# A change to a kernel

A Trainium2 kernel in raw Bass. Each change is traced through the code before it is run; then its result is given, and at the end why.

## The inputs

From the reference program:

~~~python
D_MODEL = 2048
BATCH = 1
SEQ = 256
DEPTH = 1
GRID_W = 64
CTX_LEN = 256
MIX_WIDTH = D_MODEL
DA_HEADS = 8
DA_QK_DIM = 64
DA_V_DIM = 2 * DA_QK_DIM
DA_WIDTH = DA_HEADS * DA_V_DIM
NA_HEADS = 8
NA_HEAD_DIM = 128
NA_WIDTH = NA_HEADS * NA_HEAD_DIM
NA_WIN_ROWS = 8
NA_WIN_COLS = 16
Q_BLOCK = 128
ROPE_BASE = 10000.0
NORM_EPS = 1e-6
SUBLN_EPS = 1e-5
IN_COLS = 4 * DA_WIDTH + 4 * NA_WIDTH
NA_OFF = 4 * DA_WIDTH
CHUNK = 64
D_MIX = D_MODEL
D_CONV = D_MIX // 2
D_MLSTM = D_MIX - D_CONV
CONV_K = 3
M_HEADS = 8
M_HEAD_DIM = D_MLSTM // M_HEADS
D_IN = 3 * D_CONV + 4 * D_MLSTM + 2 * M_HEADS
PEER_HEADS = 8
N_KEYS = 128
N_EXPERTS = N_KEYS * N_KEYS
PEER_TOPK = 16
PEER_QDIM = 256
PEER_HALF = PEER_QDIM // 2
PEER_BLOCK = 128
ALPHA = (2 * DEPTH) ** 0.25
BETA = (8 * DEPTH) ** -0.25
LN_EPS = 1e-5
_drawn_inputs = setup_inputs
def setup_inputs(seed=0):
    out = dict(first_inputs(seed))
    for name, value in second_inputs(seed + 1).items():
        if name != "x":
            out[name + "_2"] = value
    return out
def setup_inputs(seed=0):
    import zlib
    import numpy as np
    out = dict(_drawn_inputs(seed))
    spreads = {}
    factors = {'norm_g': 8.0,
     'b_mod': 3.572,
     'lam_q1': 8.0,
     'lam_k1': 8.0,
     'lam_q2': 3.851,
     'lam_k2': 8.0,
     'subln_g': 8.0,
     'rpb': 8.0,
     'ln_in_b_2': 4.67,
     'conv_b_2': 8.0,
     'mh_norm_g_2': 5.159,
     'ln1_b_2': 5.065,
     'ln2_b_2': 5.616}
    for name, (base, spread) in spreads.items():
        noise = np.random.default_rng([zlib.crc32(name.encode()), seed]).standard_normal(out[name].shape)
        drawn = base * np.exp(spread * noise) if base else spread * noise
        out[name] = __import__('jax').numpy.asarray(drawn.astype(out[name].dtype))
    for name, factor in factors.items():
        out[name] = (out[name] * factor).astype(out[name].dtype)
    return out
~~~

## The kernel

This version passes the check below. Parts that the changes do not touch are left out, as marked.

~~~python
import concourse.bass as bass
from concourse import mybir
from contextlib import ExitStack, contextmanager
T = 256
D = 2048
P = 128
KT = D // P
TT = T // P
WA = 1024
HEADS = 8
SLAB = 1024
LAMBDA_INIT = 0.2
MASKED = -1e30
ALPHA = 2 ** 0.25
N_KEYS = 128
TOPK = 16
N_MOD, N_WIN_A, N_WIN_B, N_OUT, N_WIN2, N_OUT2, N_WQ, N_U, N_V = 96, 64, 64, 32, 112, 32, 32, 256, 256
NRAW = 4
# ... lines 19 to 23 left out
def loop(eng, count, step=1):
    with eng.Fori(0, count // step) as i:
        yield i * step if step > 1 else i
def peer_block_kernel(nc, io):
    F, R = mybir.dt.float32, mybir.dt.float32r
# ... lines 29 to 37 left out
    def sem(name):
        used.append(nc.alloc_semaphore(name=name))
        return used[-1]
# ... lines 41 to 51 left out
    with ctx:
# ... lines 53 to 55 left out
        w_hi = [keep(f"w_hi{i}", [P, SLAB], R) for i in range(2)]
        w_lo = [keep(f"w_lo{i}", [P, SLAB], R) for i in range(2)]
        raw_ready = [lasting_sem(f"raw_ready{i}") for i in range(NRAW)]
        hi_ready = lasting_sem("hi_ready")
        lo_ready = lasting_sem("lo_ready")
        multiplied = lasting_sem("multiplied")
        HALVES = [slice(0, SLAB // 2), slice(SLAB // 2, SLAB)]
        def halves(reg, m):
            return 2 * m if reg is None else reg * 2 + 2 * m
        def past(reg, n, scale=1):
            return n if reg is None else (reg if scale == 1 else reg * scale) + n
        def pairs(eng, before, body, items=2 * HEADS):
# ... lines 68 to 74 left out
        def wait_multiplied(eng, reg, n):
            eng.wait_ge(multiplied, halves(reg, n) + 4)
# ... lines 77 to 97 left out
        def round_slab(act, reg, m):
            raw_wait(act, (reg, m))
            for x, half in enumerate(HALVES):
                act.wait_ge(multiplied, halves(reg, m) + (x + 1))
                act.activation(w_hi[m % 2][:, half], raw[:, m % NRAW, half], ACT.Copy).then_inc(hi_ready, 1)
        def split_slab(dve, reg, m):
            for x, half in enumerate(HALVES):
                dve.wait_ge(hi_ready, halves(reg, m) + (x + 1))
                dve.tensor_tensor(w_lo[m % 2][:, half], raw[:, m % NRAW, half], w_hi[m % 2][:, half].bitcast(F),
                                  ALU.subtract).then_inc(lo_ready, 1)
# ... lines 108 to 113 left out
        def feature_slab(pe, out, reg, m, half, x_hi, x_lo, cols):
            for k in range(8):
# ... lines 116 to 118 left out
                kk = 8 * half + k
                last = mm3(pe, out, (w_hi[m % 2][:, c], w_lo[m % 2][:, c]),
                           (x_hi[:, kk, cols], x_lo[:, kk, cols]), kk == 0, kk == KT - 1)
                if k % 4 == 3:
                    last.then_inc(multiplied, 1)
        def token_slab(pe, outs, reg, m, g, x_hi, x_lo):
            for k in range(2):
                pe.wait_ge(lo_ready, halves(reg, m) + (k + 1))
                c = slice(k * 512, (k + 1) * 512)
                kk = 2 * g + k
# ... lines 129 to 132 left out
                last.then_inc(multiplied, 1)
        PS = ctx.enter_context(nc.psum_tensor("PS", [P, 8, 512], F))
# ... lines 135 to 149 left out
        def chain(eng, name):
            if name not in chains:
                chains[name] = [sem(name), 0]
# ... lines 153 to 184 left out
        def transposed_round(act, done, dst_hi, rounded, banks=(0, 1)):
            for b in range(KT // 2):
                act.wait_ge(done, b + 1)
                act.activation(dst_hi[:, 2 * b:2 * b + 2, :], PS[:, banks[b % 2], :], ACT.Copy).then_inc(rounded, 1)
# ... lines 189 to 196 left out
        def norm_stats(dve, step, y, t, asked):
# ... lines 198 to 201 left out
            dve.tensor_scalar(mv[:, t, 2:3], mv[:, t, 1:2], 1e-5, None, ALU.add).then_inc(asked, 1)
# ... lines 203 to 207 left out
        with ExitStack() as first:
# ... lines 209 to 222 left out
            with ExitStack() as ph:
# ... lines 224 to 238 left out
                x_in = [sem(f"x_in{i}") for i in range(4)]
                c_in = sem("c_in")
                exp_c, silu_c, cc_round, cc_split, sq, rms_asked, rms_given, normed = (
                    sem(n) for n in ("exp_c", "silu_c", "cc_round", "cc_split", "sq", "rms_asked", "rms_given", "normed"))
                tr, tr_out, row_free, row_in, mod_tr, mod_out, lam_asked, lam_given, affine, x_round = (
                    sem(n) for n in ("tr", "tr_out", "row_free", "row_in", "mod_tr", "mod_out", "lam_asked", "lam_given",
                                     "affine", "x_round"))
                tr_outv = sem("tr_outv")
                with stage() as blk:
# ... lines 248 to 264 left out
                    def _(act):
# ... lines 266 to 271 left out
                        act.activation(cc_hi[:, :, :], cc[:, :, :, :].rearrange("p k w c -> p k (w c)"), ACT.Copy).then_inc(cc_round, 1)
                        round_slab(act, None, 0)
                        def copy_row(reg, tile):
                            wait_multiplied(act, None if reg is None else reg * 16, 8 * tile + 8)
                            act.wait_ge(row_free, tile + 1 if reg is None else reg * 2 + (tile + 1))
                            act.activation(mod_row[:, tile % 2, :], PS[:, 6 + tile % 2, :], ACT.Copy).then_inc(row_in, 1)
                        act.sem_inc(row_free, 2)
# ... lines 279 to 291 left out
                        for k in range(0, KT, 2):
                            act.wait_ge(tr, k + 1)
                            act.activation(xT[:, k, :], PS[:, k % 4, :], ACT.Copy).then_inc(tr_out, 1)
# ... lines 295 to 301 left out
                        with loop(act, 2) as q:
                            def upper(k):
                                act.wait_ge(affine, q * 8 + (k + 1))
                                act.activation(x_hi[:, q * 8 + k, :], xT[:, q * 8 + k, :], ACT.Copy).then_inc(x_round, 1)
# ... lines 306 to 313 left out
                    def _(dve):
# ... lines 315 to 350 left out
                        dve.tensor_reduce(lam[:, 0:2], lamp[:, :, :], X, ALU.add).then_inc(lam_asked, 1)
# ... lines 352 to 366 left out
                        with loop(dve, 2) as q:
                            for g in range(16):
                                split_slab(dve, q * 16, 64 + g + 1)
                                if g % 2:
                                    k = g // 2
                                    kk = q * 8 + k
                                    for w in range(2):
                                        part = xT[:, kk, w * T:(w + 1) * T]
# ... lines 375 to 380 left out
                    def _(pe):
                        pe.sem_inc(multiplied, 4)
                        pe.wait_ge(cc_split, 1)
                        def mod_pair(reg, pair):
                            for u in range(2):
# ... lines 386 to 388 left out
                                for g in range(8):
                                    m = 8 * tile + g
                                    for k in range(2):
                                        pe.wait_ge(lo_ready, halves(None if reg is None else reg * 16, m) + (k + 1))
                                        c = slice(k * 512, (k + 1) * 512)
                                        kk = 2 * g + k
                                        mm3(pe, PS[:, 6 + u, :], (cc_hi[:, kk, :], cc_lo[:, kk, :]),
                                            (w_hi[m % 2][:, c], w_lo[m % 2][:, c]), kk == 0, kk == KT - 1).then_inc(multiplied, 1)
                        def mod_transposes(reg, pair):
                            for u in range(2):
# ... lines 399 to 406 left out
                                pe.sem_inc(row_free, 1)
# ... lines 408 to 421 left out
            def project(half_name, q_sb, k_sb, v_sb, g_sb, rope, nxt, ph, more_loads):
                n = half_name
                m0 = base[n]
                src = src_a if n == "a" else src_b
                acc_free, copied, permuted, perm_free = (sem(f"{x}_{n}") for x in ("acc_free", "copied", "permuted", "perm_free"))
                staged = buf(f"staged_{n}", [P, 2, T], F, ph)
                roped = buf(f"roped_{n}", [P, 2, 2, T], F, ph)
                with stage() as blk:
# ... lines 430 to 438 left out
                    def _(act):
                        act.sem_inc(acc_free, 2)
                        for part, dst, width in ((0, q_sb, T), (1, k_sb, 2 * T)):
                            m1 = m0 + 16 * part
                            with loop(act, HEADS, 2) as j:
                                for u in range(2):
# ... lines 445 to 447 left out
                                    if not rope:
                                        act.activation(dst[:, j + u, :], PS[:, u, 0:width], ACT.Copy).then_inc(acc_free, 1)
                                        continue
                                    act.wait_ge(perm_free, j + (8 * part + u + 1))
                                    if part:
                                        act.activation(dst[:, j + u, T:2 * T], PS[:, u, T:2 * T], ACT.Copy)
                                    act.activation(staged[:, u, :], PS[:, u, 0:T], ACT.Copy).then_inc(acc_free, 1)
# ... lines 455 to 465 left out
                    def _(dve):
                        if rope:
                            dve.sem_inc(perm_free, 2)
                        step = chain(dve, f"dve_{n}")
                        rotated = sem(f"rotated_{n}")
                        for part, dst in ((0, q_sb), (1, k_sb)):
                            m1 = m0 + 16 * part
                            with loop(dve, HEADS, 2) as j:
                                for s in range(4):
                                    split_slab(dve, j * 2, m1 + s + 1)
                                for u in range(2 if rope else 0):
                                    dve.wait_ge(permuted, j + (8 * part + u + 1))
                                    dve.tensor_tensor(roped[:, u, 0, :], staged[:, u, :], cos_t, ALU.mult)
                                    dve.tensor_tensor(roped[:, u, 1, :], PS[:, 2 + u, 0:T], sin_t, ALU.mult).then_inc(rotated, 1)
                                    dve.wait_ge(rotated, j + (8 * part + u + 1))
# ... lines 481 to 485 left out
                    def _(pe):
                        for part, cols in ((0, slice(0, T)), (1, slice(0, 2 * T))):
                            m1 = m0 + 16 * part
                            with loop(pe, HEADS, 2) as j:
                                for u in range(2):
                                    pe.wait_ge(acc_free, j + (8 * part + u + 1))
                                    for half in range(2):
                                        feature_slab(pe, PS[:, u, cols], j * 2, m1 + 2 * u + half, half, x_hi, x_lo, cols)
                                for u in range(2 if rope else 0):
                                    pe.wait_ge(acc_free, j + (8 * part + u + 3))
                                    pe.matmul(PS[:, 2 + u, 0:T], perm, staged[:, u, :], start=True, stop=True)\
                                      .then_inc(permuted, 1)
                        for part, nt in ((2, 4), (3, 2)):
                            for c in range(2):
                                m1 = m0 + 16 * part + 8 * c
                                if part == 2 and c == 1:
                                    pe.wait_ge(acc_free, 18)
# ... lines 503 to 509 left out
            def attend_a(q_sb, k_sb, v_sb, g_sb, ph):
# ... lines 511 to 521 left out
                (head_in, scores, mx, nm, exps, recips, recl, p1s, attn, attnT, attnT_sb, pv, o_out, o_squared, sub_g_in,
                 weighted, mean, root, root_r) = (
                    sem("a_" + x) for x in names)
                blank = sem("a_blank")
                with stage() as blk:
# ... lines 527 to 549 left out
                    def _(pe):
# ... lines 551 to 561 left out
                        def start():
                            pe.sem_inc(o_out, 2)
# ... lines 564 to 583 left out
                    def _(dve):
# ... lines 585 to 590 left out
                        def weigh(reg, e):
# ... lines 592 to 599 left out
                            dve.scalar_tensor_tensor(at_[:, t, :], pr[t][:, 0, :], sm[:, t, 6:7], pr[t][:, 1, :],
                                                     ALU.mult, ALU.add).then_inc(attn, 1)
# ... lines 602 to 613 left out
                        part = (1.0 - LAMBDA_INIT) ** 2
# ... lines 615 to 626 left out
                    def _(act):
# ... lines 628 to 634 left out
                        def item(reg, e):
                            t = e % 2
                            act.wait_ge(attnT, past(reg, e + 1, 2))
                            act.activation(atT[:, t, :], PS[:, 4 + t, :], ACT.Copy).then_inc(attnT_sb, 1)
# ... lines 639 to 644 left out
                            act.activation(o_a[:, t, feats], PS[:, 6 + t, 0:P], ACT.Copy).then_inc(o_out, 1)
                            if reg is not None or e + 2 < 2 * HEADS:
                                exponentials(reg, e + 2)
                        def start():
                            exponentials(None, 0)
                            exponentials(None, 1)
                            act.sem_inc(o_squared, 1)
# ... lines 652 to 654 left out
            def attend_b(q_sb, k_sb, v_sb, g_sb, bias, ph):
# ... lines 656 to 661 left out
                head_in, scores, biased, mx, exps, recips, attnT, attnT_sb, pv, o_out = (
                    sem("b_" + x) for x in names)
                scale = float(P) ** -0.5
                with stage() as blk:
# ... lines 666 to 677 left out
                    def _(pe):
# ... lines 679 to 686 left out
                        def start():
                            pe.sem_inc(o_out, 2)
# ... lines 689 to 731 left out
                    def _(act):
# ... lines 733 to 738 left out
                        def item(reg, e):
                            t = e % 2
                            act.wait_ge(attnT, past(reg, e + 1, 2))
                            act.activation(atT[:, t, :], PS[:, 4 + t, :], ACT.Copy).then_inc(attnT_sb, 1)
# ... lines 743 to 754 left out
            for n in ("a", "b"):
                with ExitStack() as ph:
# ... lines 757 to 761 left out
                    if n == "b":
                        bias = buf("bias", [P, TT, HEADS, T], F, ph)
                        bias_in = sem("bias_in")
# ... lines 765 to 787 left out
            with ExitStack() as ph:
# ... lines 789 to 795 left out
                tr, rnd, cp, diag_made, gate_mm, gate_out, xin, gated, resid, squared, asked, given, prod = (
                    sem(x + "_1") for x in ("tr", "rnd", "cp", "diag_made", "gate_mm", "gate_out", "xin", "gated", "resid",
                                            "squared", "asked", "given", "prod"))
                m0 = base["out"]
                with stage() as blk:
# ... lines 801 to 812 left out
                    def _(pe):
                        both = [o_a, o_b]
                        for b in range(KT // 2):
                            if b >= 2:
                                pe.wait_ge(cp, b - 1)
                            for k in range(2):
                                for t in range(TT):
                                    kk = 2 * b + k
# ... lines 821 to 837 left out
                    def _(act):
                        for b in range(KT // 2):
                            act.wait_ge(tr, b + 1)
                            act.activation(oc_hi[:, 2 * b:2 * b + 2, :], PS[:, b % 2, :].rearrange("p (k t) -> p k t", k=2),
                                           ACT.Copy).then_inc(rnd, 1)
                        for q in range(4):
                            act.wait_ge(gate_mm, 4 * q + 4)
                            act.activation(gate_b[:, q * 512:(q + 1) * 512], PS[:, 2 + q % 2, :], ACT.Copy).then_inc(gate_out, 1)
# ... lines 846 to 861 left out
                    def _(dve):
# ... lines 863 to 873 left out
                        dve.sem_inc(gated, 2)
                        dve.wait_ge(gate_out, 4)
                        dve.wait_ge(xin, 64)
                        with loop(dve, 4, 2) as c:
                            for u in range(2):
                                for g in range(8):
                                    split_slab(dve, c * 8, m0 + 8 * u + g + 1)
                                wait_multiplied(dve, c * 8, m0 + 8 * u + 8)
# ... lines 882 to 891 left out
                        def mean_square(t):
                            dve.wait_ge(squared, t + 1)
                            dve.tensor_scalar(mv[:, t, 2:3], mv[:, t, 5:6], 1.0 / D, 1e-6, ALU.mult, ALU.add).then_inc(asked, 1)
# ... lines 895 to 919 left out
        with ExitStack() as ph:
            h_hi = buf2("h_hi", [P, KT, T], R, ph)
            h_lo = buf2("h_lo", [P, KT, T], R, ph)
# ... lines 923 to 930 left out
            tr, rnd, cp, par_in, wg_round, wg_split, gates_done, zeroed, c_copied, conv, conv_free, acc_free, vo_free = (
                sem(x + "_2") for x in ("tr", "rnd", "cp", "par_in", "wg_round", "wg_split", "gates_done", "zeroed", "c_copied",
                                        "conv", "conv_free", "acc_free", "vo_free"))
            m0 = base["in2"]
            with stage() as blk:
# ... lines 936 to 948 left out
                def _(pe):
# ... lines 950 to 958 left out
                    with loop(pe, 2 * HEADS, 2) as j:
                        for u in range(2):
                            pe.wait_ge(acc_free, j + (u + 1))
                            for half in range(2):
                                feature_slab(pe, PS[:, 6 + u, 0:T], j * 2, m0 + 48 + 2 * u + half, half, h_hi, h_lo, slice(0, T))
                    pe.wait_ge(acc_free, 2 * HEADS + 1)
# ... lines 965 to 985 left out
                def _(act):
                    transposed_round(act, tr, h_hi, rnd, banks=(6, 7))
                    act.sem_inc(acc_free, 2)
                    act.wait_ge(par_in, 48)
                    act.activation(wg_hi[:, :, :], wg[:, :, :], ACT.Copy).then_inc(wg_round, 1)
                    with loop(act, HEADS, 2) as j:
                        for u in range(2):
                            for s in range(6):
                                round_slab(act, j * 6, m0 + 6 * u + s + 1)
                            wait_multiplied(act, j * 6, m0 + 6 * u + 4)
                            act.wait_ge(conv_free, j * 3 + (3 * u + 3))
                            act.activation(c_sb[:, u, :], PS[:, 3 * u + 1, 0:T], ACT.Copy).then_inc(c_copied, 1)
                    for part, dst in ((0, q2), (1, k2)):
                        with loop(act, HEADS, 2) as j:
                            for u in range(2):
                                for s in range(2):
                                    round_slab(act, j * 2, m0 + 48 + 16 * part + 2 * u + s + 1)
                                wait_multiplied(act, j * 2, m0 + 48 + 16 * part + 2 * u + 2)
                                act.activation(dst[:, j + u, :], PS[:, 6 + u, 0:T], ACT.Copy).then_inc(acc_free, 1)
# ... lines 1005 to 1019 left out
                def _(dve):
# ... lines 1021 to 1024 left out
                    dve.sem_inc(conv_free, 6)
                    dve.wait_ge(zeroed, 1)
                    split_slab(dve, None, m0 + 1)
                    with loop(dve, HEADS, 2) as j:
                        for u in range(2):
# ... lines 1030 to 1032 left out
                            wait_multiplied(dve, j * 6, m0 + 6 * u + 6)
# ... lines 1034 to 1039 left out
                            dve.tensor_scalar(y, z[:, u, 2:T + 2], tap(2), tap(3), ALU.mult, ALU.add).then_inc(conv, 1)
                            dve.wait_ge(conv, j * 6 + (n + 2))
                            dve.scalar_tensor_tensor(y, z[:, u, 1:T + 1], tap(1), y, ALU.mult, ALU.add).then_inc(conv, 1)
                            dve.wait_ge(conv, j * 6 + (n + 3))
                            dve.scalar_tensor_tensor(y, z[:, u, 0:T], tap(0), y, ALU.mult, ALU.add).then_inc(conv, 1)
# ... lines 1045 to 1065 left out
        with ExitStack() as ph:
# ... lines 1067 to 1080 left out
            (g_abs, g_exp, g_ln, g_dve, g_tr, g_rows, g_b, g_em, g_trb, g_col, par_in, head_in, scores, tri, exps, wts, nums,
             num_sb, dens, hms, o_gate, centred, asked, given, ymr, tr, rnd, cp, neg_made) = (
                sem(x + "_3") for x in ("g_abs", "g_exp", "g_ln", "g_dve", "g_tr", "g_rows", "g_b", "g_em", "g_trb", "g_col",
# ... lines 1084 to 1086 left out
            with stage() as blk:
# ... lines 1088 to 1105 left out
                def _(act):
# ... lines 1107 to 1112 left out
                    act.activation(row[:, 0:2, :], PS[0:HEADS, 7, :].rearrange("p (a t) -> p a t", a=2), ACT.Copy).then_inc(g_rows, 1)
# ... lines 1114 to 1116 left out
                    act.activation(colb[:, :, :, :].rearrange("p t a h -> p (t a h)"), PS[:, 7, 0:32], ACT.Copy).then_inc(g_col, 1)
# ... lines 1118 to 1126 left out
                    def item(reg, e):
                        w = e % 2
                        act.wait_ge(nums, past(reg, e + 1))
                        act.activation(num[:, w, :, :], PS[:, 4 + w, 0:2 * (P + 1)].rearrange("p (t e) -> p t e", t=2),
                                       ACT.Copy).then_inc(num_sb, 1)
# ... lines 1132 to 1139 left out
                    for b in range(4):
                        act.wait_ge(tr, b + 1)
                        act.activation(mix_hi[:, 8 + 2 * b:10 + 2 * b, :], PS[:, b % 2, :].rearrange("p (k t) -> p k t", k=2),
                                       ACT.Copy).then_inc(rnd, 1)
                @blk.tensor
                def _(pe):
# ... lines 1146 to 1177 left out
                    def start():
                        pe.sem_inc(hms, 2)
# ... lines 1180 to 1192 left out
                def _(dve):
# ... lines 1194 to 1208 left out
                    dve.tensor_tensor(row[:, 6, :], row[:, 4, :], row[:, 2, :], ALU.add).then_inc(g_b, 1)
# ... lines 1210 to 1215 left out
                    def mask(reg, e):
# ... lines 1217 to 1219 left out
                        dve.tensor_tensor(ee[:, w, 2, :], PS[:, 2 + w, P:T], tri_m, ALU.add).then_inc(tri, 1)
# ... lines 1221 to 1257 left out
                    dve.tensor_scalar(hv[:, :, 2], hv[:, :, 1], 1e-5, None, ALU.add).then_inc(asked, 1)
# ... lines 1259 to 1275 left out
        with ExitStack() as ph:
            par = [buf2(f"parb{i}", [P, D], F, ph) for i in range(2)]
            par_in, acc_free, resid, asked, given, ready = (
                sem(x + "_4") for x in ("par_in", "acc_free", "resid", "asked", "given", "ready"))
            m0 = base["out2"]
            with stage() as blk:
# ... lines 1282 to 1293 left out
                def _(pe):
                    with loop(pe, 4, 2) as c:
                        for u in range(2):
                            pe.wait_ge(acc_free, c + (u + 1))
# ... lines 1298 to 1308 left out
                def _(dve):
                    step = chain(dve, "dve_out2")
                    dve.sem_inc(acc_free, 2)
                    with loop(dve, 4, 2) as c:
                        for u in range(2):
                            for g in range(8):
                                split_slab(dve, c * 8, m0 + 8 * u + g + 1)
                            wait_multiplied(dve, c * 8, m0 + 8 * u + 8)
                            for t in range(TT):
                                hh = h_buf[:, t, ds(c * 512 + u * 512, 512)]
                                i = dve.scalar_tensor_tensor(hh, hh, ALPHA, PS[:, 2 * u + t, :], ALU.mult, ALU.add)
                            i.then_inc(acc_free, 1)
                    dve.wait_ge(acc_free, 6)
                    dve.wait_ge(par_in, 32)
                    for t in range(TT):
                        norm_stats(dve, step, h_buf, t, asked)
                    for t in range(TT):
                        norm_apply(dve, step, h_buf, t, given, 0, par[0], par[1]).then_inc(ready, 1)
        second.close()
        top = ExitStack()
# ... lines 1329 to 1341 stand in the diff
            dve.wait_ge(tk, count)
            carry(dve)
            for t in range(TT):
                if k == 0:
                    i = dve.max(t8[:, t, 0:8], src[t])
                elif k == 1:
                    dve.max_index(i8[:, t, 0:8], t8[:, t, 0:8], src[t])
                    i = dve.match_replace(rest[:, t, 0:n], t8[:, t, 0:8], src[t], -3.0e38)
                elif k == 2:
                    i = dve.max(t8[:, t, 8:16], rest[:, t, 0:n])
# ... lines 1352 to 1354 left out
        with ExitStack() as ph:
            sv = nc.alloc_sbuf_tensor_at("sv", [P, TT, 2 * HEADS, TOPK], F, offset=pick_at)
            wj_at = nc.sbuf_base
            si = buf3("si", [P, TT, 2 * HEADS, TOPK], F, ph)
            spot = buf3("spot", [P, TT, HEADS, TOPK], U32, ph)
# ... lines 1360 to 1362 left out
            gs = buf3("gs", [P, TT, HEADS, 2], F, ph)
            eid = nc.alloc_sbuf_tensor_at("eid", [P, TT, 2, HEADS, TOPK], F, offset=pick_at + 3 * 2 * T * 4)
            place = buf3("place", [P, TT], F, ph)
            t8 = buf3("t8", [P, TT, TOPK], F, ph)
            i8 = buf3("i8", [P, TT, TOPK], U32, ph)
            eq = nc.alloc_sbuf_tensor_at("eq", [P, TT, 2, 256], F, offset=pick_at + 2 * T * 4)
            rest, cand = eq[:, :, 0, :], eq[:, :, 1, :]
            abu = buf3("abu", [P, TT, 2, TOPK], U32, ph)
            abf = buf3("abf", [P, TT, 2, TOPK], F, ph)
            keys = nc.alloc_sbuf_tensor_at("keys", [P, 2 * HEADS, N_KEYS], F, offset=wt_at)
            qp = nc.alloc_sbuf_tensor_at("qp", [P, 2, T], F, offset=wt_at + 2 * HEADS * N_KEYS * 4)
            tr, rnd, cp, keys_in, q_free, s_done, s_free, tk_q = (
                sem(x + "_5") for x in ("tr", "rnd", "cp", "keys_in", "q_free", "s_done", "s_free", "tk_q"))
            q0 = base["wq"]
            tk, sh, g_exp, g_ready, scattered, acc_free = (
                sem(x + "_u") for x in ("tk", "sh", "g_exp", "g_ready", "scattered", "acc_free"))
            g_in = [sem(f"g_in{i}") for i in range(GB)]
            weighed, wj_round, wj_split, late_in, asked, given, ready, out_done = (
# ... lines 1381 to 1391 stand in the diff
                    sp.dma_start(keys[:, :, :], io["keys"]).then_inc(keys_in, 16)
                    load_slabs(sp, src_wq, base["wq"], NRAW, N_WQ)
                    load_slabs(sp, src_u, base["u"], 0, NRAW)
                    load_slabs(sp, src_u, base["u"], NRAW, N_U)
                    load_slabs(sp, src_v, base["v"], 0, NRAW)
                    load_slabs(sp, src_v, base["v"], NRAW, N_V)
                    for t in range(TT):
                        sp.wait_ge(ready, t + 1)
                        sp.dma_start(io["out"][t * P:(t + 1) * P, :], hb[:, t, :]).then_inc(out_done, 16)
                    sp.wait_ge(out_done, 32)
                @blk.gpsimd
                def _(pool):
                    clear_last_stage(pool)
                    pool.wait_ge(g_blanked, 16)
                    for h in range(HEADS):
                        pool.wait_ge(g_ready, h // GH + 1)
                        for k in range(TOPK):
                            for t in range(TT):
                                pool.indirect_dma_start(g_dram, bass.IndirectOffsetOnAxis(spot[:, t, h, k:k + 1], 0),
                                                        gt[:, t, h, k:k + 1], None, compute_op=ALU.add).then_inc(scattered, 16)
# ... lines 1412 to 1418 stand in the diff
                        pool.tensor_tensor(two, two, pick[:, b, :].rearrange("p (j t) -> p j t", j=2), ALU.mult)\
                            .then_inc(weighed, 2)
                    def fetch(reg, n):
# ... lines 1422 to 1427 stand in the diff
                        weigh(None, n)
                        pool.wait_ge(weighed, n + 2)
                        fetch(None, n + 2 * GB)
                    wait_multiplied(pool, None, v0)
                    pool.wait_ge(h_stored, 16)
                    pool.dma_start(hb[:, :, :], h_dram).then_inc(late_in, 16)
                    for i, name in enumerate(("ln2_g", "ln2_b")):
                        pool.dma_start(par[i][:, :], bcast(io[name])).then_inc(late_in, 16)
                    with loop(pool, N_KEYS - 4 * GB, 2 * GB) as j:
                        for n in range(2 * GB, 4 * GB, 2):
                            weigh(j, n)
                            pool.wait_ge(weighed, j + (n + 2))
                            fetch(j, n + 2 * GB)
                    for n in range(N_KEYS - 2 * GB, N_KEYS, 2):
                        weigh(None, n)
                @blk.tensor
                def _(pe):
                    transpose_in(pe, h_buf, None, cp, tr, banks=(0, 1))
                    pe.wait_ge(cp, 8)
                    def query(reg, n):
                        r2 = None if reg is None else reg * 2
# ... lines 1449 to 1451 left out
                    def score(reg, n):
                        pe.wait_ge(q_free, n + 3 if reg is None else reg + (n + 3))
                        pe.wait_ge(s_free, n + 1 if reg is None else reg + (n + 1))
                        for t in range(TT):
                            last = pe.matmul(PS[:, 4 + n % 2, t * N_KEYS:(t + 1) * N_KEYS], qp[:, n % 2, t * P:(t + 1) * P],
# ... lines 1457 to 1459 left out
                    query(None, 1)
                    pe.wait_ge(keys_in, 16)
                    score(None, 0)
                    with loop(pe, 2 * HEADS - 2, 2) as j:
                        for u in range(2):
                            query(j, 2 + u)
                            score(j, 1 + u)
                    score(None, 2 * HEADS - 1)
                    def experts(reg, j):
                        pe.wait_ge(acc_free, j + 1 if reg is None else reg + (j + 1))
# ... lines 1470 to 1478 stand in the diff
                        for c in range(2):
                            pe.wait_ge(lo_ready, halves(None if j is None else j * 2, m) + (c + 1))
                            col = slice(c * 512, (c + 1) * 512)
                            for t in range(TT):
                                tok = slice(t * P, (t + 1) * P)
                                last = mm3(pe, PS[:, 4 * t + 2 * a + c, :], (wj_hi[n % 2][:, tok], wj_lo[n % 2][:, tok]),
                                           (w_hi[m % 2][:, col], w_lo[m % 2][:, col]), first, last_one)
                            last.then_inc(multiplied, 1)
                    expert_slab(None, v0, 0, 0, True, False)
                    pe.wait_ge(acc_free, N_KEYS + 2)
# ... lines 1489 to 1491 left out
                    with loop(pe, N_KEYS - 4, 2) as j:
# ... lines 1493 to 1498 left out
                def split_weights(act, dve, j, u):
                    n = u if j is None else j + u
                    if act is not None:
                        act.wait_ge(weighed, n // 2 * 2 + 2 if j is None else j + 2)
                        wait_multiplied(act, None if j is None else j * 2, v0 - 4 + 2 * u + 2)
                        act.activation(wj_hi[u % 2][:, :], wt[:, n, :], ACT.Copy).then_inc(wj_round, 1)
# ... lines 1505 to 1509 left out
                def _(act):
                    transposed_round(act, tr, h_hi, rnd, banks=(0, 1))
                    act.sem_inc(q_free, 2)
                    with loop(act, 2 * HEADS, 2) as j:
                        for u in range(2):
# ... lines 1515 to 1517 left out
                            act.activation(qp[:, u, :], PS[:, 2 + u, 0:T], ACT.Copy).then_inc(q_free, 1)
                    def experts(reg, j):
                        r2 = None if reg is None else reg * 2
                        for s in range(2):
                            round_slab(act, r2, m0 + 2 * j + s + 1)
                        wait_multiplied(act, r2, m0 + 2 * j + 2)
                        act.activation(wt[:, j if reg is None else reg + j, :], PS[:, 6 + j % 2, 0:T], ACT.Gelu).then_inc(acc_free, 1)
                    def gate_exp(b):
                        act.wait_ge(sh, GH * (b + 1))
                        heads = slice(GH * b, GH * (b + 1))
                        act.activation(gt[:, :, heads, :], gt[:, :, heads, :], ACT.Exp).then_inc(g_exp, 1)
                        act.preload_act_table(ACT.Gelu)
                    def walk(first, last):
                        with loop(act, last - first, 2) as j:
                            for u in range(2):
                                experts(j, first + u)
                    act.preload_act_table(ACT.Gelu)
                    act.sem_inc(acc_free, 2)
                    walk(0, J1 // 2 + 2)
# ... lines 1537 to 1543 stand in the diff
                            for s in range(2):
                                if not (last and u == 1 and s == 1):
                                    round_slab(act, None if j is None else j * 2, v0 + 2 * u + s + 1)
                    with loop(act, N_KEYS - 2, 2) as j:
                        pair(j, False)
                    for u in range(2):
                        split_weights(act, None, None, N_KEYS - 2 + u)
                        for s in range(2 - u):
                            round_slab(act, None, v0 + 2 * (N_KEYS - 2 + u) + s + 1)
                    for t in range(TT):
# ... lines 1554 to 1556 left out
                def _(dve):
                    transposed_split(dve, h_hi, h_lo, rnd, cp, banks=(0, 1))
                    dve.sem_inc(s_free, 2)
                    dve.sem_inc(tk_q, 1)
# ... lines 1561 to 1563 left out
                    def rank(reg, n):
                        r2 = None if reg is None else reg * 2
# ... lines 1566 to 1573 left out
                        dve.sem_inc(s_free, 1)
# ... lines 1575 to 1641 left out
                    def finish(b):
# ... lines 1643 to 1649 left out
                        for t in range(TT):
                            dve.tensor_scalar(row(spot, t), row(eid[:, :, 0], t), float(T), place[:, t:t + 1], ALU.mult, ALU.add)
                        dve.wait_ge(g_exp, b + 1)
                        step(dve.tensor_reduce(gs[:, :, heads, 0], gt[:, :, heads, :], X, ALU.add))
# ... lines 1654 to 1656 left out
                                                  gs[:, t, heads, 1:2].broadcast_to([P, GH, TOPK]), ALU.mult)
                        i.then_inc(g_ready, 1)
                    step(dve.tensor_tensor(eq[:, 0, 0, 0:P], ident, cst[:, C_IOTA:C_IOTA + P], ALU.mult))
                    step(dve.tensor_reduce(place[:, 0:1], eq[:, 0, 0, 0:P], X, ALU.add))
                    step(dve.tensor_scalar(place[:, 1:2], place[:, 0:1], float(P), None, ALU.add))
                    dve.sem_inc(tk, 1)
                    with loop(dve, GH + 1) as h:
                        picks(h, 0)
                    finish(0)
                    with loop(dve, GH - 1) as h:
# ... lines 1667 to 1675 stand in the diff
                            for s in range(2):
                                split_slab(dve, j * 2, v0 + 2 * u + s + 1)
                    for u in range(2):
                        split_weights(None, dve, None, N_KEYS - 2 + u)
                        for s in range(2 - u):
                            split_slab(dve, None, v0 + 2 * (N_KEYS - 2 + u) + s + 1)
                    dve.wait_ge(late_in, 48)
                    wait_multiplied(dve, None, v0 + N_V)
                    for t in range(TT):
                        for c in range(4):
                            hh = hb[:, t, c * 512:(c + 1) * 512]
                            i = dve.scalar_tensor_tensor(hh, hh, ALPHA, PS[:, 4 * t + c, :], ALU.mult, ALU.add)
# ... lines 1688 to 1727 left out
def lay_out(i):
# ... lines 1729 to 1732 left out
    half = lambda o: np.concatenate([feature_slabs(w_in[:, o:o + 2 * WA]), token_slabs(w_in[:, o + 2 * WA:o + 4 * WA])])
# ... lines 1734 to 1770 left out
~~~

## The check

Each version is built for the chip and then run in the instruction-level simulator with its race detector on. The run must end, and the outputs must be finite and agree with the reference within bounds. A version can fail by a data race, a semaphore race, a deadlock, NaN or inf, wrong values, a read of memory that it has not written, or a refusal by the build. The simulator fills memory that was never written with NaN and refuses most reads of bytes that still belong to an earlier tile.

## Change 1, to the kernel above

~~~diff
--- before.py
+++ after.py
@@ -1329,13 +1329,13 @@
         ctx.enter_context(top)
         def buf3(name, shape, dt=F, where=top):
             return where.enter_context(nc.sbuf_tensor(name, shape, dt))
-        GB = 4
+        GB = 2
         pick_at = nc.sbuf_base
-        pick = buf3("pick", [P, GB, 2 * T])
+        pick = buf3("pick", [P, 4, 2 * T])
         hT = top.enter_context(ExitStack())
         h_hi_at = nc.sbuf_base
-        h_hi = buf3("h2_hi", [P, KT, T], R, hT)
-        h_lo = buf3("h2_lo", [P, KT, T], R, hT)
+        h_both = buf3("h2", [P, KT, 2, T], R, hT)
+        h_hi, h_lo = h_both[:, :, 0, :], h_both[:, :, 1, :]
         wt_at = nc.sbuf_base
         wt = buf3("wt", [P, N_KEYS, T])
         def top_step(dve, k, src, n, tk, count):
@@ -1381,11 +1381,14 @@
                 sem(x + "_6") for x in ("weighed", "wj_round", "wj_split", "late_in", "asked", "given", "ready", "out_done"))
             hb = nc.alloc_sbuf_tensor_at("hb", [P, TT, D], F, offset=h_hi_at)
             par = [nc.alloc_sbuf_tensor_at(f"parc{i}", [P, D], F, offset=h_hi_at + (TT + i) * D * 4) for i in range(2)]
+            low_out, gelued = (sem(x + "_u") for x in ("low_out", "gelued"))
+            part = pick[:, GB:2 * GB, :].rearrange("p a (b t) -> p (a b) t", b=2)
             m0 = base["u"]
             v0 = base["v"]
             HEAD_SLABS = 8
             GH = HEADS // 2
             J1 = HEADS * HEAD_SLABS // 2
+            JW = J1 + 2
             with stage() as blk:
                 @blk.sync
                 def _(sp):
@@ -1412,7 +1415,7 @@
                         pool.wait_ge(scattered, 16 * TT * TOPK * (h + 1))
                     def weigh(reg, n):
                         b = n // 2 % GB
-                        pool.wait_ge(acc_free, past(reg, n + 4))
+                        pool.wait_ge(gelued, max(JW, n + 2) if reg is None else reg + (n + 2))
                         wait_multiplied(pool, None if reg is None else reg * 2, v0 + 2 * n - 16)
                         pool.wait_ge(g_in[b], past(reg, 16 * (n // (2 * GB) + 1), 2))
                         two = wt[:, n:n + 2, :] if reg is None else wt[:, ds(reg + n, 2), :]
@@ -1422,6 +1425,7 @@
                         two = g_by_row[:, n:n + 2, :] if reg is None else g_by_row[:, ds(reg + n, 2), :]
                         pool.dma_start(pick[:, n // 2 % GB, :].rearrange("p (j t) -> p j t", j=2), two)\
                             .then_inc(g_in[n // 2 % GB], 16)
+                    pool.wait_ge(acc_free, JW + 2)
                     for n in range(0, 2 * GB, 2):
                         fetch(None, n)
                     for n in range(0, 2 * GB, 2):
@@ -1470,9 +1474,28 @@
                         r2 = None if reg is None else reg * 2
                         for half in range(2):
                             feature_slab(pe, PS[:, 6 + j % 2, 0:T], r2, m0 + 2 * j + half, half, h_hi, h_lo, slice(0, T))
-                    with loop(pe, N_KEYS, 2) as j:
+                    def experts_wide(reg, j):
+                        pe.wait_ge(acc_free, past(reg, j + 1))
+                        r2 = None if reg is None else reg * 2
+                        for half in range(2):
+                            m = m0 + 2 * j + half
+                            for k in range(8):
+                                if k % 4 == 0:
+                                    pe.wait_ge(lo_ready, halves(r2, m) + (k // 4 + 1))
+                                c = slice(k * P, (k + 1) * P)
+                                kk = 8 * half + k
+                                pe.matmul(PS[:, 6 + j % 2, :], w_hi[m % 2][:, c], h_both[:, kk, :, :].rearrange("p a t -> p (a t)"),
+                                          start=(kk == 0), stop=False)
+                                last = pe.matmul(PS[:, 6 + j % 2, 0:T], w_lo[m % 2][:, c], h_hi[:, kk, :],
+                                                 start=False, stop=(kk == KT - 1))
+                                if k % 4 == 3:
+                                    last.then_inc(multiplied, 1)
+                    with loop(pe, JW, 2) as j:
                         for u in range(2):
                             experts(j, u)
+                    with loop(pe, N_KEYS - JW, 2) as j:
+                        for u in range(2):
+                            experts_wide(j, JW + u)
                     def expert_slab(j, m, n, a, first, last_one):
                         if a == 0:
                             pe.wait_ge(wj_split, past(j, n + 1))
@@ -1537,7 +1560,26 @@
                     gate_exp(0)
                     walk(J1 // 2 + 2, J1 + 2)
                     gate_exp(1)
-                    walk(J1 + 2, N_KEYS)
+                    def wide(reg, j):
+                        r2 = None if reg is None else reg * 2
+                        for s in range(2):
+                            round_slab(act, r2, m0 + 2 * j + s + 1)
+                        wait_multiplied(act, r2, m0 + 2 * j + 2)
+                        act.wait_ge(acc_free, past(reg, j + 1))
+                        act.activation(part[:, j % 2, :], PS[:, 6 + j % 2, T:2 * T], ACT.Copy).then_inc(low_out, 1)
+                    def gelu(reg, j):
+                        act.wait_ge(acc_free, past(reg, j + 3))
+                        act.activation(wt[:, past(reg, j), :], part[:, 2 + j % 2, :], ACT.Gelu).then_inc(gelued, 1)
+                    act.sem_inc(gelued, JW)
+                    act.wait_ge(g_ready, 2)
+                    wide(None, JW)
+                    wide(None, JW + 1)
+                    gelu(None, JW)
+                    with loop(act, N_KEYS - JW - 2, 2) as j:
+                        for u in range(2):
+                            wide(j, JW + 2 + u)
+                            gelu(j, JW + 1 + u)
+                    gelu(None, N_KEYS - 1)
                     def pair(j, last):
                         for u in range(2):
                             split_weights(act, None, j, u)
@@ -1667,9 +1709,15 @@
                         picks(h, GH + 1)
                     dve.wait_ge(tk, HEADS * per + 1)
                     finish(1)
-                    with loop(dve, N_U - HEADS * HEAD_SLABS - 4, NRAW) as i:
-                        for s in range(NRAW):
-                            split_slab(dve, i, m0 + HEADS * HEAD_SLABS + 4 + s + 1)
+                    def add_low(reg, j):
+                        dve.wait_ge(low_out, past(reg, j - JW + 1))
+                        dve.wait_ge(gelued, past(reg, j - 1))
+                        dve.tensor_tensor(part[:, 2 + j % 2, :], PS[:, 6 + j % 2, 0:T], part[:, j % 2, :], ALU.add).then_inc(acc_free, 1)
+                    with loop(dve, N_KEYS - JW, 2) as j:
+                        for u in range(2):
+                            for s in range(2):
+                                split_slab(dve, j * 2, m0 + 2 * (JW + u) + s + 1)
+                            add_low(j, JW + u)
                     with loop(dve, N_KEYS - 2, 2) as j:
                         for u in range(2):
                             split_weights(None, dve, j, u)
~~~

### Trace

1. Hunks in order.
 - `GB` goes 4→2, while `pick` stays `[P, 4, 2T]`, so 8192 bytes as before.
 - `h_hi` and `h_lo` become interleaved views of one `h2` tensor. The total is still 32768 bytes.
 - New semaphores `low_out` and `gelued`; `part` views `pick` slots 2 and 3; `JW` = 34.
 - Pool's `weigh` waits on `gelued` instead of `acc_free`, and a wait for `acc_free` 36 precedes the first fetch.
 - PE does j = 0..33 as before and j = 34..127 through `experts_wide`, banks 6 and 7, 512 columns.
 - ACT gets `wide` and `gelu`.
 - DVE gets `add_low` between the splits.

2. Layout of `pick`. `sv` covers bytes 0..2047 from `pick_at`, `eq` 2048..6143, `eid` 6144..8191. `part[:,0:2]` is 4096..6143 and `part[:,2:4]` is 6144..8191. Could ACT overwrite `eq` or `eid` while ranking still uses them? The first write into `part` follows `act.wait_ge(g_ready, 2)`, and that increment sits on the last instruction of `finish(1)`. DVE writes `part[:,2:4]` after its own `finish(1)`. Pool's fetches use slots 0 and 1 and come after `pool.wait_ge(g_ready, ...)` for heads 4..7. These are closed.

3. Operands of `experts_wide`. `h_both[:, kk, :, :]` flattened is 512 contiguous fp32, exactly one 2 KiB bank, within the Trainium skill's PSUM rule of one bank per matmul output. `start=(kk == 0)` appears on the first wide matmul only. It clears the bank's bits and sets all 512 columns, so the narrow matmul into `0:T` adds. Columns 0..255 collect hi·hi + lo·hi, and columns 256..511 collect hi·lo. Their sum is the three-term product. `add_low` takes one PSUM and one SBUF input, which DVE may do. The strided `h_hi` keeps the shape `[P, KT, T]` for its writers.

4. Counts of `acc_free`: ACT gives 2 plus 34 Gelus = 36, then DVE gives 94, ending at 130.
 - `add_low(j)` brings it to j+3, which is what `gelu(j)` waits for.
 - PE for j waits j+1, so `add_low(j-2)` has freed the same bank. For j = 34 the value 35 means the Gelu of 32 is done.
 - `wide(j)` waits j+1 before overwriting `part[j%2]`, last read by `add_low(j-2)`.
 - The final `pe.wait_ge(acc_free, N_KEYS + 2)` asks for 130 and gets it.

5. `gelued`: `act.sem_inc(gelued, JW)` can fire before the earlier Gelus finish. Does Pool then read unfinished `wt`? The new `pool.wait_ge(acc_free, JW + 2)` needs all 36 ACT increments. DVE's first increment comes only after `low_out` 1, from a later ACT instruction, so it cannot stand in for a missing one. `gelu(j)` gives j+1, and `weigh(n)` waits n+2, covering rows n and n+1. `add_low(j)` waits j-1, which is `gelu(j-2)`. No hole here.

6. Deadlock over the wide part.
 - `wide(34)` rounds slabs 69 and 70. DVE splits 69 and 70, then waits `low_out` 1.
 - PE finishes 68 and 69, ACT copies, and `add_low(34)` raises `acc_free` to 37.
 - DVE splits 71 and 72; `wide(35)` completes; `gelu(34)` sees 37.
 - `wide(36)` rounds 73 and 74, PE passes 37, and DVE has done `add_low(35)`.
 - The middle repeats this. At the end j = 126, 127 round and split up to slab 256 = `v0`. ACT's loop covers `wide` 36..127 and `gelu` 35..126, then `gelu(127)`.
 DVE's splits total 188, as before, so the chain advances.

7. PSUM conflicts: ACT reads bank 6+j%2 after `wait_multiplied`; DVE reads it after `low_out`. PE is then in the other bank, or stopped on `acc_free`. No two engines meet in one bank.

8. Now the fetch ring with `GB = 2`. Slot b is `n // 2 % GB`, and each fetch adds 16 to `g_in[b]`. The Pool loop is `loop(pool, N_KEYS - 4 * GB, 2 * GB)`, so j = 0, 4, 8, ..., 116, with n = 4 and 6. The wait in `weigh` is `past(reg, 16 * (n // (2 * GB) + 1), 2)`, and `past` gives `reg * scale + n`, hence 2j + 32. Does that follow the ring?

9. Slot 0 by hand. Prologue fetches 0 and 4 give 16, then 32.
 - j = 0: `weigh` of row 4 waits 32, correct; fetch 8 leads to 48.
 - j = 4: row 8 needs 48, the wait asks 40. If the increment arrives whole, 40 still means 48. Fetch 12 leads to 64.
 - j = 8: row 12 needs 64, the wait asks 48, which the fetch of row 8 already reached.
 - j = 60: needs 272, asks 152.
 - j = 116: needs 496, asks 264.
 The old step of 8 rows per 16 counts matched the scale 2; a step of 4 rows needs 4 per row. The literal 2 is unchanged context. Slot 1 has the same figures.

10. Might another wait cover it? Between `fetch(j, n + 4)` and the next `weigh` of that slot, Pool waits on `gelued`, on `multiplied`, on `weighed` and on the other slot's `g_in`. None of them depends on the fetch's DMA. The Trainium skill's DMA page says data has landed only at the full completion count, and issue from Pool's own queue orders nothing for a later read. So at j = 8 `tensor_tensor` reads `pick[:, 0, :]` while the DMA that writes it is unordered. The tail waits, 16·32 = 512 for n = 124, are right but come too late.

11. Opposite direction: the fetch into a slot follows `pool.wait_ge(weighed, ...)`, so it does not overwrite a live read. The remaining fault is the read after the DMA write.

12. Weighing. Steps 2 to 7 show the wide accumulation consistent. The ring wait is short from j = 4 on and plainly stale from j = 8, on every schedule, since no edge orders the DMA before the read. Old gate values could also give wrong numbers, but the race detector should report the unordered pair on `pick` first. Forecast: a data race between Pool's gate fetch and its multiply.

Verdict before the run: it fails with a data race (chance of passing: 4 in 100).

### Result

The version failed with a semaphore race.

~~~text
SemaphoreRace: Pool (I-13992) waits for semaphore $113 g_in0 >= 40, which can be met part-way through Pool (I-11570) (incremented it to 48): on hardware the wait may pass before all of it has landed.
~~~

## Trying a fix

Steps 8 to 10 found this fault. Pool's wait `g_in0 >= 40` is the j = 4 case, and 48 is the ring's count there. The scale must follow the ring: 16 counts per `2 * GB` rows, so 4 per row.

~~~diff
--- before.py
+++ after.py
@@ -1418,5 +1418,5 @@
                         pool.wait_ge(gelued, max(JW, n + 2) if reg is None else reg + (n + 2))
                         wait_multiplied(pool, None if reg is None else reg * 2, v0 + 2 * n - 16)
-                        pool.wait_ge(g_in[b], past(reg, 16 * (n // (2 * GB) + 1), 2))
+                        pool.wait_ge(g_in[b], past(reg, 16 * (n // (2 * GB) + 1), 16 // (2 * GB)))
                         two = wt[:, n:n + 2, :] if reg is None else wt[:, ds(reg + n, 2), :]
                         pool.tensor_tensor(two, two, pick[:, b, :].rearrange("p (j t) -> p j t", j=2), ALU.mult)\
~~~

With scale 4 the loop waits run 32, 48 and so on to 496 for both slots, and the tail asks 512, which is the number the fetches deliver. Each slot has one fetch in flight, so every wait is for a full count. No count exceeds its producer, so no new deadlock arises. The risk is a second fault hidden in the wide part, around `gelued`, `acc_free` or the reuse of `pick`; steps 2 to 7 make that unlikely. Chance of passing: 84 in 100.

The patched version passed the check.

The run confirms that a scale of 4 removes the semaphore race and that no second fault shows in the wide part; the patched version was not run on a chip. The patch cures the fault: each `g_in` wait now asks for the full count of the fetch that it needs. It gives up nothing of the change, since that fetch must land before the multiply anyway. The printed lines show no other place to mend.

## Why change 1 failed

The Trainium skill's DMA page decides the case: a DMA's semaphore counts engines that finish independently, and only the full increment means that all data landed. Before the change `GB = 4` protected the line, because 16 counts per 8 rows is the literal 2. With the smaller ring and the old literal, a chip could multiply by stale gate values (not run).

The trace in hindsight. Steps 8 and 9 found the wrong scale. Step 9 then passed over the first short wait with "If the increment arrives whole, 40 still means 48". That assumption was never checked: the count climbs as separate engines finish, so the wait can be met with half of the fetch's increments in. That is the listed semaphore race, one trip before the wait that is short by a whole DMA.

Step 12 put the unordered read of `pick` first and forecast a data race, although the partial wait at j = 4 stands earlier in Pool's program and is just as certain. The failure was forecast rightly and its kind was not. Steps 10 and 11 hold; the later stale reads are the same fault, and the scale in the patched version removes them too.

Steps 2 to 7 named no second fault, and the patched version keeps all that code.

To carry over. When a ring's slot count changes, recompute every wait's coefficient of the loop register as increment per trip divided by rows per trip. A wait on a DMA semaphore for a value between multiples of 16 can be met part-way through an increment, which the check reports as a semaphore race; here it came one trip before the first wait that was short by a whole DMA.
